# A change to a kernel

A Trainium2 kernel in raw Bass. Each change is traced through the code before it is run; then its result is given, and at the end why.

## The inputs

From the reference program:

~~~python
D_MODEL = 1024
BATCH = 1
SEQ = 256
DEPTH = 2
PLE_DIM = 256
MLA_HEADS = 8
MLA_NOPE = 64
MLA_ROPE = 32
MLA_V = 64
MLA_QK = MLA_NOPE + MLA_ROPE
MLA_Q_LORA = 384
MLA_KV_LORA = 128
ROPE_THETA = 10000.0
Q_BLOCK = 128
FNET_GROUPS = 4
GQA_Q_HEADS = 8
GQA_KV_HEADS = 2
GQA_GROUP = GQA_Q_HEADS // GQA_KV_HEADS
GQA_HEAD_DIM = 64
WINDOW = 128
WIN_BLOCK = 128
FFN_DIM = -(-8 * D_MODEL // (3 * 256)) * 256
RMS_EPS = 1e-6
IN_SPLITS = (MLA_Q_LORA, MLA_KV_LORA, MLA_ROPE,
             GQA_Q_HEADS * GQA_HEAD_DIM, GQA_KV_HEADS * GQA_HEAD_DIM, GQA_KV_HEADS * GQA_HEAD_DIM,
             D_MODEL, D_MODEL, D_MODEL)
IN_COLS = sum(IN_SPLITS)
N_HEADS = 16
HEAD_DIM = 64
ATTN_DIM = N_HEADS * HEAD_DIM
ROT_DIM = HEAD_DIM // 4
ROPE_THETA_2 = 500000.0
D_FF = 2816
FFN_RESIDUAL_WEIGHT = 0.5
N_A_LAYERS = DEPTH // 2
N_B_LAYERS = DEPTH - N_A_LAYERS
DILATION_PAIRS = ((128, 1), (512, 4), (2048, 16))
MOBA_BLOCK = 256
MOBA_TOPK = 3
MOBA_Q_CHUNK = 32
def setup_inputs(seed=0):
    out = dict(first_inputs(seed))
    for name, value in second_inputs(seed + 1).items():
        if name != "x":
            out[name + "_2"] = value
    return out
def setup_inputs(seed=0):
    import zlib
    import numpy as np
    out = dict(_drawn_inputs(seed))
    spreads = {}
    factors = {'mla_q_norm': 3.635,
     'gqa_sink': 5.743,
     'ffn1_norm_2': 8.0,
     'mix_norm_2': 8.0,
     'ffn2_norm_2': 8.0,
     'kv_norm_2': 8.0,
     'final_norm_2': 2.727}
    for name, (base, spread) in spreads.items():
        noise = np.random.default_rng([zlib.crc32(name.encode()), seed]).standard_normal(out[name].shape)
        drawn = base * np.exp(spread * noise) if base else spread * noise
        out[name] = __import__('jax').numpy.asarray(drawn.astype(out[name].dtype))
    for name, factor in factors.items():
        out[name] = (out[name] * factor).astype(out[name].dtype)
    return out
~~~

## The kernel

This version passes the check below. Parts that the changes do not touch are left out, as marked.

~~~python
import math
from contextlib import ExitStack
import numpy as np
import concourse.bass as bass
from concourse import mybir
P = 128
S = 256
T = S // P
D = 1024
DT = D // P
DEPTH = 2
PLE = 256
EPS = 1e-6
H1 = 8
NOPE, ROPE, VD = 64, 32, 64
QK = NOPE + ROPE
# ... lines 17 to 20 left out
FGROUPS = 4
FW = D // FGROUPS
Z_SMALL = LORA + ROPE + H1 * G_HD + 2 * G_KV * G_HD
# ... lines 24 to 26 left out
Z_CUTS = (0, 512, 1024, Z_SMALL)
FFN = 2816
CH = 256
NCH = FFN // CH
H2, HD2, ROT = 16, 64, 16
# ... lines 32 to 35 left out
BIG = 1e30
# ... lines 37 to 53 left out
HF_Z, HF_UQ, HF_UKV, HF_F, HF_GB, HF_BB, HF_GA, HF_BA, HF_GC, HF_BC, HF_OUT, HF_PROJ, HF_DOWN, HF_PG = (
# ... lines 55 to 58 left out
TN_MIX, TN_C, TN_QC, TN_KC, TN_Q, TN_K, TN_HEAD, TN_P, TN_MERGE, TN_FFN, TN_HID, TN_PLE = (
# ... lines 60 to 72 left out
PROBS = 3
# ... lines 74 to 79 left out
    half_done=len(HALF1), turn_done=len(TURN1), score_done=2 * H1, gu_done=2 * NCH, pair_done=H1,
    half_hi=3 * FGROUPS, turn_hi=TURN1.count("v") - 6, pair_hi=H1,
    squared=14, inverse=14, gain_in=48, aux_in=32, silu=2 * NCH,
    h_ready=6, c_ready=2, x_ready=6, e_ready=2, merged=2,
# ... lines 84 to 86 left out
for _c, (_one, _) in CLASSES.items():
# ... lines 88 to 100 left out
    def ffn(gu, hf):
        out = [*plain(1), ("gu_done", gu + 2)]
        for c in range(1, NCH):
            out += [*plain(1), ("gu_done", gu + 2 * c + 2), *plain(1)]
        return [*out, ("half_done", hf + 2)]
# ... lines 106 to 112 left out
    for units, hf in ((4, HF_GA), (2, HF_BA), (4, HF_GC), (2, HF_BC),
                      (4, HF_OUT), (1, HF_PROJ)):
# ... lines 115 to 129 left out
    def at(self, name, n):
        key = {"landed": "landed", "gain_in": "gain_in"}.get(name.rstrip("0123456789"), name)
        per = PER_LAYER[key]
        if self.layer is None:
            v = DEPTH * per + n
        elif n >= 0:
            v = self.layer * per + n
        else:
            assert DEPTH == 2
            v = self.layer * (per + n)
        if self.chunk is not None:
            v = v + self.chunk * PER_CHUNK[key]
        return v if key in BY_DMA else v + BASE
    def read(self, cls, k):
        one, two = CLASSES[cls]
        if self.layer is None and k >= 0:
            return two[k], f"{cls}_read_{two[k]}", two[: k + 1].count(two[k])
        if k >= 0:
            return one[k], f"{cls}_read_{one[k]}", one[: k + 1].count(one[k])
        e = one[len(one) + k]
        return e, f"{cls}_read_{e}", one[: len(one) + k + 1].count(e) - one.count(e)
# ... lines 151 to 157 left out
def two_blocks(nc, A, out):
    ctx = ExitStack()
    with ctx:
        def sb(name, shape, dt=F32):
            return ctx.enter_context(nc.sbuf_tensor(name, shape, dt))
# ... lines 163 to 168 left out
        xs = sb("xs", [P, T, D])
        h = sb("h", [P, T * D])
        act_hi = sb("act_hi", [P, DT, S], F32R)
        act_lo = sb("act_lo", [P, DT, S], F32R)
        gains = sb("gains", [P, 2, D])
        hid = sb("hid", [P, T, CH])
# ... lines 175 to 182 left out
        stat = sb("stat", [P, 16, 2])
# ... lines 184 to 196 left out
        with block1:
            def b1(name, shape, dt=F32):
                return block1.enter_context(nc.sbuf_tensor(name, shape, dt))
# ... lines 200 to 219 left out
        with block2:
            def b2(name, shape, dt=F32):
                return block2.enter_context(nc.sbuf_tensor(name, shape, dt))
# ... lines 223 to 229 left out
        ps = ctx.enter_context(nc.psum_tensor("ps", [P, 8, 512], F32))
        hq = h[:, 0:T * H1 * QK].rearrange("p (t h c) -> p t h c", t=T, h=H1)
        ht = h[:, :].rearrange("p (t n) -> p t n", t=T)
# ... lines 233 to 238 left out
        def sem(name):
            if name not in sems:
                sems[name] = ctx.enter_context(nc.semaphore(name))
            return sems[name]
        counted = [sem(name) for name in PER_LAYER if name not in BY_DMA]
        landed = [sem(f"landed{s}") for s in range(SLOTS)]
        s_in = {n: sem(f"in_{n}") for n in ("x", "pos", "const", "mask", "out")}
# ... lines 246 to 261 left out
        def _(sp):
            w = Place()
            def load(u, parts):
                sp.wait_ge(sem("lo"), w.at("lo", u - SLOTS + 1))
# ... lines 266 to 274 left out
            def ffn_units(u, names, li):
                wg, wu, wd = names
                def gu(u, k0, n0):
                    v = raw[:, u % SLOTS, :].rearrange("p (k g n) -> p k g n", k=4, g=2)
                    parts = []
                    for g, name in enumerate((wg, wu)):
                        src = A[name][bass.ds(li, 1), k0 * P:(k0 + 4) * P, bass.ds(n0, CH)]
                        parts.append((v[:, :, g, :], src.rearrange("a (k p) n -> p (a k) n", p=P)))
                    load(u, parts)
                def down(u, row0):
                    v = u_view(raw, u, 2, D)
                    parts = []
                    for k in range(2):
                        src = A[wd][bass.ds(li, 1), bass.ds(row0 + k * P, P), :]
# ... lines 289 to 307 left out
            with sp.Fori(0, DEPTH) as li:
                w.layer = li
                for c in range(3):
                    n0, cols = Z_CUTS[c], Z_CUTS[c + 1] - Z_CUTS[c]
# ... lines 312 to 314 left out
                for j in range(2):
                    cols = H1 * QK // 2
# ... lines 317 to 361 left out
            def shared(k0, kts, n0, cols):
# ... lines 363 to 384 left out
        def _(pe):
            w = Place()
            def free_before(cls, k):
                _, name, n = w.read(cls, k - 2)
                pe.wait_ge(sem(name), w.at(name, n))
            def was_read(cls, k):
                _, name, n = w.read(cls, k)
                pe.wait_ge(sem(name), w.at(name, n))
            def unit_there(u):
                pe.wait_ge(sem("lo"), w.at("lo", u + 1))
# ... lines 395 to 412 left out
            def rows(k, name, n, src=None, ahead=AHEAD_TWO):
                src = ht if src is None else src
# ... lines 415 to 448 left out
                                last.then_inc(sem("half_done"), 1)
                            elif t == T - 1:
                                last.then_inc(sem("used"), 1)
            def ffn(u, gu, tn, hf, ready, between=None):
# ... lines 453 to 474 left out
                        pe.wait_ge(sem("gu_read_v"), w.at("gu_read_v", n + t + 1))
                        turn(tn + t, lambda j: hid[:, t, j * P:(j + 1) * P], CH // P)
                def down(u, tn, tiles=range(T), start=False, stop=False, between=None):
                    unit_there(u)
                    hi, lo = (tail[:, 0], tail[:, 1]) if stop else (hid_hi, hid_lo)
# ... lines 480 to 493 left out
                            last.then_inc(sem("half_done"), 1)
# ... lines 495 to 522 left out
            def head(i, sc, tn, q, k, v, causal):
                rows = q[0].shape[0]
                def score():
                    free_before("score", sc)
                    for t in range(T):
                        cols = (t + 1) * P if causal else S
# ... lines 529 to 566 left out
            def attend(heads, values, others):
                n = len(heads)
                for s in range(n):
                    if 1 <= s < n - 1:
                        heads[s + 1][0]()
                    if s == 2:
                        was_read("half", values + T - 1)
                    if s == 2 + n // 2:
                        was_read("half", values + 2 * T - 1)
                    if s >= 2:
                        heads[s - 2][2]()
                    if s >= 1:
                        heads[s - 1][1]()
                    if s in others:
                        others[s]()
# ... lines 582 to 596 left out
            def layer1():
                ready, turn_first = rows(TN_MIX, "h_ready", 0, ahead=AHEAD_ONE)
                turn_first(0)
                for c in range(3):
                    cols = Z_CUTS[c + 1] - Z_CUTS[c]
# ... lines 602 to 621 left out
                        last.then_inc(sem("half_done"), 1)
                cols = H1 * QK // 2
# ... lines 624 to 635 left out
                        last.then_inc(sem("half_done"), 1)
# ... lines 637 to 650 left out
                    last.then_inc(sem("half_done"), 1)
# ... lines 652 to 660 left out
                        last.then_inc(sem("half_done"), 1)
# ... lines 662 to 674 left out
                    last.then_inc(sem("half_done"), 1)
# ... lines 676 to 711 left out
                            last.then_inc(sem("half_done"), 1)
# ... lines 713 to 799 left out
            def value_block(c, j, t, hi, lo, steps=None):
                unit, half = u + 2 * c + j, hf + 2 * c + t
# ... lines 802 to 813 left out
                    last.then_inc(sem("half_done"), 1)
# ... lines 815 to 831 left out
                        last.then_inc(sem("half_done"), 1)
# ... lines 833 to 880 left out
            wide_here(o2_hi, o2_lo, ready)
            ready = ffn_here(h_rows(AHEAD_ONE)[0])
            turn_k, last_k = head_turner("k_ready", 2, k2)
            wide_here(act_hi, act_lo, beside({(1, 4 + e): lambda e=e: turn_k(e) for e in range(4)}, ready))
            turn_q, last_q = head_turner("q_ready", 2, q2)
            heads = heads_here(H2)
            ready = mix(heads, H2 // 2, o2_hi, o2_lo, beside_values(turn_q))
# ... lines 888 to 893 stand in the diff
        def _(act):
            w = Place()
            done = [0]
            def split(n):
                for _ in range(n):
                    u = done[0]
                    if w.layer is None and u == len(ENDS2):
                        return
                    act.wait_ge(landed[u % SLOTS], w.at(f"landed{u % SLOTS}", 32 * (u // SLOTS + 1)))
                    if not at_start:
                        name, k = w.end_of(u - SLOTS)
                        act.wait_ge(sem(name), w.at(name, k))
                    words = unit_words(u) if w.layer is not None else UW
                    nc.scalar.activation(whi[:, u % SLOTS, 0:words], raw[:, u % SLOTS, 0:words], ACT.Copy)\
                        .then_inc(sem("hi"), 1)
                    done[0] += 1
            def turned_hi(k, dst, n=4):
                act.wait_ge(sem("turn_done"), w.at("turn_done", k + 1))
                nc.scalar.activation(dst, ps[:, 2 + k % 2, 0:n * P].rearrange("p (j c) -> p j c", j=n),
                                     ACT.Copy).then_inc(sem("turn_hi"), 1)
            def turned_copy(k, dst, n=4, rows=P):
                act.wait_ge(sem("turn_done"), w.at("turn_done", k + 1))
                nc.scalar.activation(dst, ps[0:rows, 2 + k % 2, 0:n * P].rearrange("p (j c) -> p j c", j=n),
                                     ACT.Copy).then_inc(sem("turn_read_a"), 1)
            def turned_rows_hi(k, tiles=range(T), dst=act_hi):
                for t in tiles:
                    for g in range(2):
                        turned_hi(k + 2 * t + g, dst[:, 4 * g:4 * g + 4, t * P:(t + 1) * P])
            def half_there(hf):
                act.wait_ge(sem("half_done"), w.at("half_done", hf + 1))
            def half_bank(hf, banks=1):
                return ps[:, 4 + 2 * (hf % 2):4 + 2 * (hf % 2) + banks, :].rearrange("p b n -> p (b n)")
            def square(n, src):
                words = src.shape[-1]
                act.wait_ge(sem("squared"), w.at("squared", n))
# ... lines 929 to 940 stand in the diff
                def chunk(gu, tn):
                    silu(gu, 0, tn)
                    hidden_hi(tn)
# ... lines 944 to 951 stand in the diff
                with act.Fori(0, NCH - 3) as i:
                    w.chunk = i
                    chunk(gu + 4, tn + 2)
                w.chunk = None
                done[0] += 3 * (NCH - 4)
                last = NCH - 1
                gu, tn = gu + 2 * last, tn + 2 * last
                hidden_hi(tn - T)
                silu(gu, 0, tn - T)
                split(1)
                hidden_hi(tn, (0,), tail[:, 0])
                silu(gu, 1, tn - T)
                split(1)
                hidden_hi(tn, (1,), tail[:, 0])
            def exps(i, scale=None, sink_h=None, causal=False):
                _, nm, sm, _, es = soft_of(i)
                if causal:
                    _, name, k = w.read("score", i)
# ... lines 970 to 974 left out
                for t in range(T):
                    cols = (t + 1) * P if causal else S
                    src = prob[:, i % PROBS, t, 0:cols] if scale is None else ps[:, i % 2, t * S:t * S + cols]
                    last = nc.scalar.activation(prob[:, i % PROBS, t, 0:cols], src, ACT.Exp, bias=nm[:, t:t + 1],
                                                scale=scale or (-1.0 if causal else 1.0),
                                                accum_out=sm[:, t:t + 1])
                last.then_inc(sem("expd" if scale is None else "score_read_a"), 1)
            def probs_turned(sc, tn, causal):
# ... lines 983 to 988 left out
                else:
                    nc.scalar.activation(probT[:, sc % 2, :, :], bank, ACT.Copy).then_inc(sem("turn_read_a"), 1)
            def pair_hi(pair, dst):
                act.wait_ge(sem("pair_done"), w.at("pair_done", pair + 1))
                src = ps[:, 3 if w.layer is None else 5 + 2 * (pair % 2), 0:S]
                nc.scalar.activation(dst, src, ACT.Copy).then_inc(sem("pair_hi"), 1)
            def layer1():
# ... lines 996 to 998 left out
                    act.wait_ge(sem("half_read_v"), w.at("half_read_v", HF_Z + t + 1))
# ... lines 1000 to 1005 left out
                cols = H1 * QK // 2
                for j in range(2):
                    for t in range(T):
                        half_there(HF_UQ + 2 * j + t)
                        nc.scalar.activation(h[:, t * 2 * cols + j * cols:t * 2 * cols + (j + 1) * cols],
                                             half_bank(HF_UQ + 2 * j + t)[:, 0:cols], ACT.Copy)\
                            .then_inc(sem("half_read_a"), 1)
# ... lines 1013 to 1016 left out
                for t in range(T):
                    half_there(HF_UKV + t)
                    kv = half_bank(HF_UKV + t, 2).rearrange("p (h c) -> p h c", h=H1)
                    nc.scalar.activation(kfull[:, t, :, 0:NOPE], kv[:, :, 0:NOPE], ACT.Copy)
                    nc.scalar.activation(v1[:, t, :, :], kv[:, :, NOPE:NOPE + VD], ACT.Copy)\
                        .then_inc(sem("half_read_a"), 1)
                def width_hi(g):
# ... lines 1024 to 1030 stand in the diff
                    nc.scalar.activation(four_hi[:, 2 * g:2 * g + 2, :],
                                         half_bank(hf).rearrange("p (j c) -> p j c", j=2), ACT.Copy)\
                        .then_inc(sem("half_hi"), 1)
# ... lines 1034 to 1043 left out
                def other(x):
# ... lines 1045 to 1052 left out
                        split(1)
                    if x in (1, 3):
                        for t in range(T):
# ... lines 1056 to 1062 stand in the diff
                    head_exps(s + 1)
                    if s >= 1 and s % 2 == 0:
                        pair = (s - 1) // 2
# ... lines 1066 to 1072 left out
                split(1)
                for gate_hf, before in ((HF_GA, ("half_read_v", 6 + 12 + 4)), (HF_GC, ("merged", 2))):
                    split(2)
# ... lines 1076 to 1082 stand in the diff
                        split(2)
                for t in range(T):
                    turned_hi(TN_P + t, hid_hi[:, :, t * P:(t + 1) * P], PLE // P)
                split(1)
                turned_rows_hi(TN_MERGE, (0,))
# ... lines 1088 to 1090 left out
                def copy_proj(t):
                    half_there(HF_PROJ + t)
                    nc.scalar.activation(gate[:, t, :], half_bank(HF_PROJ + t, 2), ACT.Copy)\
                        .then_inc(sem("half_read_a"), 1)
                def square_half(n, hf):
                    half_there(hf)
                    square(n, half_bank(hf, 2))
                def square_x(n, t, ready):
                    act.wait_ge(sem("x_ready"), w.at("x_ready", ready))
                    square(n, xs[:, t, :])
# ... lines 1101 to 1115 stand in the diff
                turned_rows_hi(TN_PLE, (0,))
                split(1)
                turned_rows_hi(TN_PLE, (1,))
                split(2)
                def gate_e(t):
                    half_there(HF_PG + t)
                    nc.scalar.activation(ht[:, t, :], half_bank(HF_PG + t, 2), ACT.Sigmoid)\
                        .then_inc(sem("half_read_a"), 1)
                def square_e(n, t):
                    act.wait_ge(sem("e_ready"), w.at("e_ready", t + 1))
                    square(n, ht[:, t, :])
                gate_e(0)
# ... lines 1128 to 1136 stand in the diff
            for t in range(T):
                act.dma_start(posq[:, t:t + 1], A["positions"][0, t * P:(t + 1) * P].rearrange("(p a) -> p a", a=1))\
                    .then_inc(s_in["pos"], 16)
            act.dma_start(freq[:, :], A["freq1"][0:1, :].partition_broadcast(P).rearrange("p a n -> p (a n)")).then_inc(s_in["pos"], 16)
            act.dma_start(cs2[:, :, :, :], A["trig2"][:, :, :].rearrange("c (t p) n -> p c t n", p=P)).then_inc(s_in["const"], 16)
            act.wait_ge(s_in["x"], 16)
# ... lines 1143 to 1158 left out
            done[0] = SLOTS
            sq, tn, hf, gu, hv = T, 0, 0, 0, 0
# ... lines 1161 to 1174 stand in the diff
                        square_tile(hv - T, t)
# ... lines 1176 to 1184 stand in the diff
                    early()
# ... lines 1186 to 1200 stand in the diff
                    for g in range(2):
                        turned_copy(tn + 2 * t + g, qT2[:, 4 * g:4 * g + 4, t * P:(t + 1) * P])
# ... lines 1203 to 1213 stand in the diff
                    if s in (2, 6, 8, 10, 14):
                        split(1)
                    if s >= 2 and s % 2:
                        pair = (s - 2) // 2
                        pair_hi((sc // 2) + pair, o2_hi[:, pair, :])
# ... lines 1219 to 1253 stand in the diff
        @blk.vector
        def _(dve):
# ... lines 1256 to 1258 left out
            def link(ins):
                ins.then_inc(sem("v_link"), 1)
                links[0] += 1
                dve.wait_ge(sem("v_link"), w.at("v_link", links[0]))
            def split(n):
                for _ in range(n):
                    u = done[0]
                    if w.layer is None and u == len(ENDS2):
                        return
                    dve.wait_ge(sem("hi"), w.at("hi", u + 1))
                    words = unit_words(u) if w.layer is not None else UW
                    nc.vector.tensor_tensor(wlo[:, u % SLOTS, 0:words], raw[:, u % SLOTS, 0:words],
                                            whi[:, u % SLOTS, 0:words].bitcast(F32), ALU.subtract)\
                        .then_inc(sem("lo"), 1)
                    done[0] += 1
            def rest(dst, src, hi):
                return nc.vector.tensor_tensor(dst, src, hi.bitcast(F32), ALU.subtract)
# ... lines 1276 to 1285 left out
            def turned_rows_lo(k, t=None, lo=act_lo, hi=act_hi):
                for tt in range(T) if t is None else (t,):
                    for g in range(2):
                        at = (slice(None), slice(4 * g, 4 * g + 4), slice(tt * P, (tt + 1) * P))
                        turned_lo(k + 2 * tt + g, lo[at], hi[at])
            def half_there(hf):
                dve.wait_ge(sem("half_done"), w.at("half_done", hf + 1))
            def half_bank(hf, banks=1):
                return ps[:, 4 + 2 * (hf % 2):4 + 2 * (hf % 2) + banks, :].rearrange("p b n -> p (b n)")
            def scaled(n, g, dst, src, cols=None):
                dve.wait_ge(sem("inverse"), w.at("inverse", n + 1))
                dve.wait_ge(sem(f"gain_in{g % 2}"), w.at(f"gain_in{g % 2}", 16 * (g // 2 + 1)))
# ... lines 1298 to 1308 stand in the diff
                        turned_lo(tn + t, lo[at], hi[at], CH // P)
                def chunk(gu, tn):
                    times_up(gu, 0)
                    hidden_lo(tn)
# ... lines 1313 to 1320 stand in the diff
                with dve.Fori(0, NCH - 3) as i:
                    w.chunk = i
                    chunk(gu + 4, tn + 2)
                w.chunk = None
                done[0] += 3 * (NCH - 4)
                hi_n[0] += T * (NCH - 4)
                gu, tn = gu + 2 * (NCH - 1), tn + 2 * (NCH - 1)
                hidden_lo(tn - T)
                times_up(gu, 0)
                split(1)
                hidden_lo(tn, (0,), tail[:, 1], tail[:, 0])
                times_up(gu, 1)
# ... lines 1333 to 1339 stand in the diff
                if add is None:
                    link(nc.vector.tensor_reduce(mx, ps[:, i % 2, :].rearrange("p (t n) -> p t n", t=T),
                                                 AX.X, ALU.max))
                    nc.vector.tensor_scalar(nm, mx, -scale, None, ALU.mult).then_inc(sem("shift"), 1)
# ... lines 1344 to 1347 left out
                if sink_h is None:
                    for t in range(T):
                        cols = (t + 1) * P if causal else S
# ... lines 1351 to 1356 left out
                for t in range(T):
                    cols = (t + 1) * P if causal else S
# ... lines 1359 to 1363 left out
                _, name, n = w.read("score", i)
# ... lines 1365 to 1367 left out
            def normalise(i, ready, with_sink=False, causal=False):
                _, _, sm, rs, es = soft_of(i)
# ... lines 1370 to 1373 left out
                for t in range(T):
                    cols = (t + 1) * P if causal else S
# ... lines 1376 to 1378 left out
            def pair_lo(pair, dst, hi):
                dve.wait_ge(sem("pair_hi"), w.at("pair_hi", pair + 1))
                src = ps[:, 3 if w.layer is None else 5 + 2 * (pair % 2), 0:S]
                rest(dst, src, hi).then_inc(sem("pair_read_v"), 1)
            def residual(n, g, hf, t):
                scaled(n, g, ht[:, t, :], half_bank(hf, 2)).then_inc(sem("half_read_v"), 1)
                _, name, k = w.read("half", hf)
# ... lines 1386 to 1394 stand in the diff
                turned_rows_lo(TN_MIX, 1)
                def z_half(c, t):
# ... lines 1397 to 1403 stand in the diff
                z_half(0, 1)
                for t in range(T):
                    scaled(2 + 2 * t, 1, zs[:, t, 0:Q_LORA], zs[:, t, 0:Q_LORA], (0, Q_LORA))
                    scaled(3 + 2 * t, 1, zs[:, t, Q_LORA:LORA], zs[:, t, Q_LORA:LORA], (Q_LORA, LORA))\
# ... lines 1408 to 1422 left out
                def width_lo(g):
                    nonlocal half_hi
# ... lines 1425 to 1431 stand in the diff
                    half_hi += 1
                    dve.wait_ge(sem("half_hi"), w.at("half_hi", half_hi))
                    rest(four_lo[:, 2 * g:2 * g + 2, :],
                         half_bank(HF_F + 3 * g + 2).rearrange("p (j c) -> p j c", j=2),
                         four_hi[:, 2 * g:2 * g + 2, :]).then_inc(sem("half_read_v"), 1)
# ... lines 1437 to 1451 left out
                def other(x):
# ... lines 1453 to 1459 left out
                    for c, t in {5: ((0, 0), (0, 1)), 7: ((1, 0),), 8: ((1, 1),)}.get(x, ()):
                        hf = HF_BB + 2 * c + t
                        half_there(hf)
                        n0 = c * (D // 2)
                        times_gate(ht, t, n0, n0 + D // 2, HF_GB + 2 * c + t, half_bank(hf))
                    if x == 0:
                        done[0] += 2
                        dve.wait_ge(sem("lo"), w.at("lo", done[0]))
                    if x != 7:
                        split(1)
                def times_gate(dst, t, n0, n1, gate_hf, src):
                    _, name, k = w.read("half", gate_hf)
                    dve.wait_ge(sem(name), w.at(name, k))
                    nc.vector.tensor_tensor(dst[:, t, n0:n1], gate[:, t, n0:n1], src, ALU.mult)\
                        .then_inc(sem("half_read_v"), 1)
                head_shifts(0)
                other(0)
                for s in range(heads + 1):
                    head_shifts(s + 1)
                    if s >= 1 and s % 2 == 0:
                        pair = (s - 1) // 2
                        k = pair % (H1 // 2)
                        hi, lo = (co_hi, co_lo) if pair < H1 // 2 else (oc_hi, oc_lo)
# ... lines 1483 to 1486 left out
                def add_branch(t, gate_hf, hf, ready):
                    half_there(hf)
                    times_gate(gate, t, 0, D, gate_hf, half_bank(hf, 2))
                    _, name, k = w.read("half", hf)
# ... lines 1491 to 1501 left out
                add_branch(0, HF_GC, HF_BC, "h_ready")
                turned_rows_lo(TN_MERGE, 0)
                split(1)
                add_branch(1, HF_GC + 1, HF_BC + 1, "h_ready")
                turned_rows_lo(TN_MERGE, 1)
                split(3)
# ... lines 1508 to 1520 stand in the diff
                residual(11, 4, HF_DOWN + 1, 1)
                split(1)
                turned_rows_lo(TN_PLE, 1)
                split(2)
                def embed(t):
                    _, name, k = w.read("half", HF_PG + t)
                    dve.wait_ge(sem(name), w.at(name, k))
                    nc.vector.tensor_tensor(ht[:, t, :], ht[:, t, :], gate[:, t, :], ALU.mult)\
                        .then_inc(sem("e_ready"), 1)
                def add_embedded(n, t):
                    link(scaled(n, 5, ht[:, t, :], ht[:, t, :]))
                    nc.vector.tensor_tensor(xs[:, t, :], xs[:, t, :], ht[:, t, :], ALU.add)\
# ... lines 1533 to 1553 stand in the diff
            n_parts = [0]
            def parts(ins):
                ins.then_inc(s_parts, 1)
                n_parts[0] += 1
            dve.wait_ge(s_in["pos"], 64)
            for src, dst in ((posk[:, :], ki), (posq[:, :], posi)):
# ... lines 1560 to 1580 left out
                assert links[0] == PER_LAYER["v_link"], links
                assert hi_n[0] == PER_LAYER["turn_hi"] + T, hi_n
            w.layer = None
            done[0], links[0], hi_n[0] = SLOTS, 0, T
# ... lines 1585 to 1591 stand in the diff
                    nc.vector.tensor_tensor(xs[:, t, :], xs[:, t, :], half_bank(hf + t, 2), ALU.add)\
                        .then_inc(sem("half_read_v"), 1)
                else:
                    nc.vector.scalar_tensor_tensor(xs[:, t, :], half_bank(hf + t, 2), scale, xs[:, t, :],
                                                   ALU.mult, ALU.add).then_inc(sem("half_read_v"), 1)
            def add_and_norm(scale=None, lo=act_lo, hi=act_hi):
# ... lines 1598 to 1606 stand in the diff
                turned_rows_lo(tn, 1, lo, hi)
# ... lines 1608 to 1614 stand in the diff
                for t in range(T):
                    for g in range(2):
# ... lines 1617 to 1620 left out
            def attend(sc, mask_n):
                nonlocal tn
                dve.wait_ge(s_in["mask"], 16 * mask_n)
                for i in range(H2):
                    head_turns[sc + i] = tn + i
                for s in range(H2 + 3):
                    if s < H2:
                        shifts(sc + s, add=mask, scale=float(HD2) ** -0.5, causal=True)
                    if s >= 4 and s % 2 == 0:
                        pair = (s - 3) // 2
                        pair_lo(sc // 2 + pair, o2_lo[:, pair, :], o2_hi[:, pair, :])
                    if 1 <= s <= H2:
                        normalise(sc + s - 1, ("expd", sc + s), causal=True)
                    if s in (3, 7, 9, 11, 15):
                        split(1)
                tn += H2
# ... lines 1637 to 1666 left out
            for t in range(T):
                if t:
                    add_tile(t, 0.5)
                scaled(n + t, n // 2, ht[:, t, :], xs[:, t, :]).then_inc(sem("result"), 1)
        @blk.gpsimd
        def _(pool):
            w = Place()
            links = [0]
            def link(ins):
                ins.then_inc(sem("g_link"), 1)
                links[0] += 1
                pool.wait_ge(sem("g_link"), w.at("g_link", links[0]))
            def inverse(n):
# ... lines 1680 to 1682 left out
                nc.gpsimd.tensor_tensor(stat[:, c, 1:2], stat[:, c, 1:2], half_pow[:, :], ALU.pow)\
                    .then_inc(sem("inverse"), 1)
            def load_gain(row, slot, after=None):
                if after is not None:
                    pool.wait_ge(sem(after[0]), w.at(*after))
                pool.dma_start(gains[:, slot, :], A["gains"][bass.ds(row, 1), :].partition_broadcast(P)
                               .rearrange("p a n -> p (a n)")).then_inc(sem(f"gain_in{slot}"), 16)
# ... lines 1690 to 1708 left out
            def layer1(li):
# ... lines 1710 to 1716 left out
                pool.wait_ge(sem("half_read_v"), w.at("half_read_v", HF_Z + 6))
# ... lines 1718 to 1724 left out
                pool.wait_ge(sem("half_read_a"), w.at("half_read_a", 4))
# ... lines 1726 to 1740 left out
                            pool.wait_ge(sem("lo"), w.at("lo", u))
                            pool.wait_ge(sem("hi"), w.at("hi", u + 1))
                            nc.gpsimd.tensor_tensor(wlo[:, u % SLOTS, :], raw[:, u % SLOTS, :],
                                                    whi[:, u % SLOTS, :].bitcast(F32), ALU.subtract)\
                                .then_inc(sem("lo"), 1)
# ... lines 1746 to 1794 left out
            for which in range(2):
# ... lines 1796 to 1799 left out
                src = angle
                for part in (part1, part2, part3):
                    table(nc.gpsimd.tensor_scalar(whole, turns_, -part, None, ALU.mult))
                    table(nc.gpsimd.tensor_tensor(near, whole, src, ALU.add))
                    src = near
# ... lines 1805 to 1842 left out
                    pool.wait_ge(sem("half_read_a"), w.at("half_read_a", after - T + t + 1))
# ... lines 1844 to 1865 left out
def host_constants():
# ... lines 1867 to 1870 left out
    half = ROPE // 2
    freq1 = (np.float32(THETA1) ** (-np.arange(half, dtype=np.float32) / np.float32(half)))
    freq1 = freq1.astype(np.float32).reshape(1, half)
    half = ROT // 2
# ... lines 1875 to 1881 left out
    first = np.where(count > 0, np.log(np.maximum(count, 1)) * HD2 ** 0.5, -BIG)
# ... lines 1883 to 1917 left out
~~~

## The check

Each version is built for the chip and then run in the instruction-level simulator with its race detector on. The run must end, and the outputs must be finite and agree with the reference within bounds. A version can fail by a data race, a semaphore race, a deadlock, NaN or inf, wrong values, a read of memory that it has not written, or a refusal by the build. The simulator fills memory that was never written with NaN and refuses most reads of bytes that still belong to an earlier tile.

## Change 1, to the kernel above

~~~diff
--- before.py
+++ after.py
@@ -888,6 +888,9 @@
             ffn_here(ready)
         def stat_of(w, n):
             return n % PER_LAYER["squared"] if w.layer is not None else n
+        def scale_of(w, n):
+            c = stat_of(w, n)
+            return stat[:, c, 1:2]
         def soft_of(i):
             return [soft[:, n, i % 4, :] for n in range(5)]
         @blk.scalar
@@ -929,12 +932,15 @@
                 nc.scalar.activation(junk[:, 0:words], src, ACT.Square, scale=float(words) ** -0.5,
                                      accum_out=stat[:, stat_of(w, n), 0:1])\
                     .then_inc(sem("squared"), 1)
-            def ffn(gu, tn, silu_n):
+            def inverse_there(n):
+                act.wait_ge(sem("inverse"), w.at("inverse", n + 1))
+            def ffn(gu, tn, norm):
                 def silu(gu, t, tn=None):
                     act.wait_ge(sem("gu_done"), w.at("gu_done", gu + t + 1))
                     if tn is not None:
                         act.wait_ge(sem("turn_done"), w.at("turn_done", tn + t + 1))
-                    nc.scalar.activation(hid[:, t, :], ps[:, t, 0:CH], ACT.Silu).then_inc(sem("silu"), 1)
+                    nc.scalar.activation(hid[:, t, :], ps[:, t, 0:CH], ACT.Silu, scale=scale_of(w, norm + t))\
+                        .then_inc(sem("silu"), 1)
                 def hidden_hi(tn, tiles=range(T), dst=hid_hi):
                     for t in tiles:
                         turned_hi(tn + t, dst[:, :, t * P:(t + 1) * P], CH // P)
@@ -944,8 +950,10 @@
                     split(1)
                     silu(gu, 1, tn)
                     split(2)
+                inverse_there(norm)
                 silu(gu, 0)
                 split(1)
+                inverse_there(norm + 1)
                 silu(gu, 1)
                 split(1)
                 chunk(gu + 2, tn)
@@ -1024,7 +1032,8 @@
                     for t in range(T):
                         hf = HF_F + 3 * g + t
                         half_there(hf)
-                        nc.scalar.activation(fa_hi[:, t, :], half_bank(hf), ACT.Copy).then_inc(sem("half_hi"), 1)
+                        nc.scalar.activation(fa_hi[:, t, :], half_bank(hf), ACT.Copy, scale=scale_of(w, t))\
+                            .then_inc(sem("half_hi"), 1)
                 def tokens_hi(g):
                     hf = HF_F + 3 * g + 2
                     half_there(hf)
@@ -1056,7 +1065,7 @@
                             half_there(HF_GB + x - 1 + t)
                             n0 = x // 2 * (D // 2)
                             nc.scalar.activation(gate[:, t, n0:n0 + D // 2], half_bank(HF_GB + x - 1 + t),
-                                                 ACT.Sigmoid).then_inc(sem("half_read_a"), 1)
+                                                 ACT.Sigmoid, scale=scale_of(w, t)).then_inc(sem("half_read_a"), 1)
                 head_exps(0)
                 other(0)
                 for s in range(heads + 1):
@@ -1076,7 +1085,7 @@
                     for t in range(T):
                         half_there(gate_hf + t)
                         act.wait_ge(sem(before[0]), w.at(before[0], before[1] - 1 + t))
-                        nc.scalar.activation(gate[:, t, :], half_bank(gate_hf + t, 2), ACT.Sigmoid)\
+                        nc.scalar.activation(gate[:, t, :], half_bank(gate_hf + t, 2), ACT.Sigmoid, scale=scale_of(w, t))\
                             .then_inc(sem("half_read_a"), 1)
                         split(1)
                     if gate_hf != HF_GC:
@@ -1101,15 +1110,15 @@
                 square_half(6, HF_OUT)
                 split(1)
                 square_half(7, HF_OUT + 1)
+                copy_proj(0)
+                split(1)
                 square_x(8, 0, 1)
-                copy_proj(0)
-                split(1)
-                square_x(9, 1, 2)
                 turned_rows_hi(TN_FFN, (0,))
                 copy_proj(1)
                 split(1)
                 turned_rows_hi(TN_FFN, (1,))
-                ffn(0, TN_HID, 0)
+                square_x(9, 1, 2)
+                ffn(0, TN_HID, 8)
                 square_half(10, HF_DOWN)
                 split(1)
                 square_half(11, HF_DOWN + 1)
@@ -1128,9 +1137,9 @@
                 square_e(12, 0)
                 split(1)
                 gate_e(1)
-                square_x(13, 0, 5)
-                square_e(14, 1)
+                square_e(13, 1)
                 turned_rows_hi(len(TURN1) + TN_MIX, (0,))
+                square_x(14, 0, 5)
                 square_x(15, 1, 6)
                 split(1)
             act.dma_start(posk[:, :], A["positions"][0:1, :].partition_broadcast(P).rearrange("p a n -> p (a n)")).then_inc(s_in["pos"], 16)
@@ -1161,14 +1170,14 @@
             def square_tile(ready, t):
                 act.wait_ge(sem("half_read_v"), w.at("half_read_v", ready + t + 1))
                 square(sq + t, xs[:, t, :])
-            def next_rows(early=0, again=False, dst=act_hi):
+            def next_rows(again=False, dst=act_hi):
                 nonlocal sq, tn
+                turned_rows_hi(tn, (0,), dst)
+                split(1)
                 square_tile(hv - T, 0)
-                split(early)
-                turned_rows_hi(tn, (0,), dst)
+                split(1)
+                turned_rows_hi(tn, (1,), dst)
                 square_tile(hv - T, 1)
-                split(1)
-                turned_rows_hi(tn, (1,), dst)
                 sq, tn = sq + T, tn + 4
                 if again:
                     for t in range(T):
@@ -1176,9 +1185,9 @@
                     sq += T
             def ffn_here():
                 nonlocal tn, hf, gu, hv
-                ffn(gu, tn, 0)
+                ffn(gu, tn, sq - T)
                 tn, hf, gu, hv = tn + 2 * NCH, hf + T, gu + 2 * NCH, hv + T
-            def copy_out(dst, early=None, late=False):
+            def copy_out(dst, norm, early=None, late=False):
                 nonlocal hf
                 split(1)
                 if early is not None:
@@ -1186,15 +1195,16 @@
                 split(1)
                 for t in range(T):
                     half_there(hf + t)
-                    nc.scalar.activation(dst[:, t, :], half_bank(hf + t, 2), ACT.Copy)\
+                    inverse_there(norm + t)
+                    nc.scalar.activation(dst[:, t, :], half_bank(hf + t, 2), ACT.Copy, scale=scale_of(w, norm + t))\
                         .then_inc(sem("half_read_a"), 1)
                     if t == 0 or not late:
                         split(1)
                 hf += T
-            def copy_values(c, t):
+            def copy_values(c, t, norm):
                 half_there(hf + 2 * c + t)
-                nc.scalar.activation(v2[:, t, c * 512:(c + 1) * 512], half_bank(hf + 2 * c + t), ACT.Copy)\
-                    .then_inc(sem("half_read_a"), 1)
+                nc.scalar.activation(v2[:, t, c * 512:(c + 1) * 512], half_bank(hf + 2 * c + t), ACT.Copy,
+                                     scale=scale_of(w, norm + t)).then_inc(sem("half_read_a"), 1)
             def turn_queries(between=0):
                 nonlocal tn
                 for t in range(T):
@@ -1203,11 +1213,11 @@
                     if t == 0:
                         split(between)
                 tn += 4
-            def attend(sc):
+            def attend(sc, norm):
                 nonlocal tn, hf
-                copy_values(0, 0)
+                copy_values(0, 0, norm)
                 exps(sc, causal=True)
-                copy_values(0, 1)
+                copy_values(0, 1, norm)
                 for s in range(1, H2 + 2):
                     if s < H2:
                         exps(sc + s, causal=True)
@@ -1219,35 +1229,36 @@
                     if 1 <= s <= H2:
                         probs_turned(sc + s - 1, tn + s - 1, True)
                     if s in (3, 4):
-                        copy_values(1, s - 3)
+                        copy_values(1, s - 3, norm)
                 tn += H2
                 hf += 2 * T
             turned_rows_hi(tn, (1,))
             tn += 4
             ffn_here()
-            next_rows(early=1)
-            copy_out(q2)
-            copy_out(k2, early=turn_queries)
+            next_rows()
+            copy_out(q2, sq - T)
+            copy_out(k2, sq - T, early=turn_queries)
             tn += 4
             split(1)
-            attend(0)
+            attend(0, sq - T)
             hf, hv = hf + T, hv + T
-            next_rows(early=1)
+            next_rows()
             ffn_here()
-            next_rows(early=1, again=True, dst=o2_hi)
-            copy_out(k2, late=True)
+            next_rows(again=True, dst=o2_hi)
+            shared = sq - 2 * T
+            copy_out(k2, shared, late=True)
             turned_rows_hi(tn, (0,))
             split(1)
             turned_rows_hi(tn, (1,))
             tn += 4
             ffn_here()
-            next_rows(early=1)
+            next_rows()
             tn += 4
-            copy_out(q2)
+            copy_out(q2, sq - T)
             turn_queries(between=1)
-            attend(H2)
+            attend(H2, shared)
             hf, hv = hf + T, hv + T
-            next_rows(early=1)
+            next_rows()
             ffn_here()
             for t in range(T):
                 square_tile(hv - T, t)
@@ -1298,11 +1309,16 @@
                 row = gains[:, g % 2, :] if cols is None else gains[:, g % 2, cols[0]:cols[1]]
                 return nc.vector.scalar_tensor_tensor(dst, src, stat[:, stat_of(w, n), 1:2], row,
                                                       ALU.mult, ALU.mult)
-            def ffn(gu, tn, first=None):
+            def gained(g, dst, src):
+                dve.wait_ge(sem(f"gain_in{g % 2}"), w.at(f"gain_in{g % 2}", 16 * (g // 2 + 1)))
+                return nc.vector.tensor_tensor(dst, src, gains[:, g % 2, :], ALU.mult)
+            def inverse_there(n):
+                dve.wait_ge(sem("inverse"), w.at("inverse", n + 1))
+            def ffn(gu, tn, norm, first=None):
                 def times_up(gu, t):
                     dve.wait_ge(sem("silu"), w.at("silu", gu + t + 1))
-                    nc.vector.tensor_tensor(hid[:, t, :], hid[:, t, :], ps[:, t, CH:2 * CH], ALU.mult)\
-                        .then_inc(sem("gu_read_v"), 1)
+                    nc.vector.scalar_tensor_tensor(hid[:, t, :], ps[:, t, CH:2 * CH], scale_of(w, norm + t),
+                                                   hid[:, t, :], ALU.mult, ALU.mult).then_inc(sem("gu_read_v"), 1)
                 def hidden_lo(tn, tiles=range(T), lo=hid_lo, hi=hid_hi):
                     for t in tiles:
                         at = (slice(None), slice(None), slice(t * P, (t + 1) * P))
@@ -1313,8 +1329,10 @@
                     split(1)
                     times_up(gu, 1)
                     split(2)
+                inverse_there(norm)
                 times_up(gu, 0)
                 split(1)
+                inverse_there(norm + 1)
                 times_up(gu, 1)
                 split(1)
                 chunk(gu + 2, tn)
@@ -1333,7 +1351,8 @@
                 if first is not None:
                     first()
                 hidden_lo(tn, (1,), tail[:, 1], tail[:, 0])
-                split(1)
+                if first is None:
+                    split(1)
             def shifts(i, add=None, scale=1.0, sink_h=None, causal=False):
                 mx, nm, _, _, _ = soft_of(i)
                 dve.wait_ge(sem("score_done"), w.at("score_done", i + 1))
@@ -1386,9 +1405,9 @@
                 dve.wait_ge(sem(name), w.at(name, k))
                 nc.vector.tensor_tensor(xs[:, t, :], xs[:, t, :], ht[:, t, :], ALU.add)\
                     .then_inc(sem("x_ready"), 1)
-            def norm_x(n, g, t, ready):
+            def norm_x(g, t, ready):
                 dve.wait_ge(sem("x_ready"), w.at("x_ready", ready))
-                scaled(n, g, ht[:, t, :], xs[:, t, :]).then_inc(sem("h_ready"), 1)
+                gained(g, ht[:, t, :], xs[:, t, :]).then_inc(sem("h_ready"), 1)
             def layer1():
                 nonlocal half_hi
                 half_hi = 0
@@ -1397,7 +1416,10 @@
                     hf = HF_Z + 2 * c + t
                     n0, cols = Z_CUTS[c], Z_CUTS[c + 1] - Z_CUTS[c]
                     half_there(hf)
-                    nc.vector.tensor_copy(zs[:, t, n0:n0 + cols], half_bank(hf)[:, 0:cols])\
+                    if c == 0:
+                        inverse_there(t)
+                    nc.vector.tensor_scalar(zs[:, t, n0:n0 + cols], half_bank(hf)[:, 0:cols], scale_of(w, t), None,
+                                            ALU.mult)\
                         .then_inc(sem("half_read_v"), 1)
                 z_half(0, 0)
                 split(1)
@@ -1425,7 +1447,8 @@
                     for t in range(T):
                         half_hi += 1
                         dve.wait_ge(sem("half_hi"), w.at("half_hi", half_hi))
-                        rest(fa_lo[:, t, :], half_bank(HF_F + 3 * g + t), fa_hi[:, t, :])\
+                        nc.vector.scalar_tensor_tensor(fa_lo[:, t, :], half_bank(HF_F + 3 * g + t), scale_of(w, t),
+                                                       fa_hi[:, t, :].bitcast(F32), ALU.mult, ALU.subtract)\
                             .then_inc(sem("half_read_v"), 1)
                 def tokens_lo(g):
                     nonlocal half_hi
@@ -1508,13 +1531,13 @@
                 residual(6, 2, HF_OUT, 0)
                 split(1)
                 residual(7, 2, HF_OUT + 1, 1)
-                norm_x(8, 3, 0, 1)
+                norm_x(3, 0, 1)
                 turned_rows_lo(TN_FFN, 0)
                 split(1)
-                norm_x(9, 3, 1, 2)
+                norm_x(3, 1, 2)
                 split(1)
                 turned_rows_lo(TN_FFN, 1)
-                ffn(0, TN_HID)
+                ffn(0, TN_HID, 8)
                 residual(10, 4, HF_DOWN, 0)
                 turned_rows_lo(TN_PLE, 0)
                 split(1)
@@ -1533,21 +1556,22 @@
                         .then_inc(sem("x_ready"), 1)
                 embed(0)
                 add_embedded(12, 0)
+                norm_x(6, 0, 5)
                 embed(1)
-                norm_x(13, 6, 0, 5)
-                link(scaled(14, 5, ht[:, 1, :], ht[:, 1, :]))
+                link(scaled(13, 5, ht[:, 1, :], ht[:, 1, :]))
                 turned_rows_lo(len(TURN1) + TN_MIX, 0)
                 nc.vector.tensor_tensor(xs[:, 1, :], xs[:, 1, :], ht[:, 1, :], ALU.add)\
                     .then_inc(sem("x_ready"), 1)
                 split(1)
-                norm_x(15, 6, 1, 6)
+                norm_x(6, 1, 6)
                 split(1)
             def turn_of(i):
                 return TN_HEAD + i if w.layer is not None else head_turns[i]
             half_hi = 0
             w.layer = 0
+            dve.wait_ge(s_in["x"], 16)
             for t in range(T):
-                scaled(t, 0, ht[:, t, :], xs[:, t, :]).then_inc(sem("h_ready"), 1)
+                gained(0, ht[:, t, :], xs[:, t, :]).then_inc(sem("h_ready"), 1)
             split(1)
             turned_rows_lo(TN_MIX, 0)
             split(2)
@@ -1585,7 +1609,7 @@
             n, tn, hf, gu = T, 0, 0, 0
             head_turns = {}
             def norm_tile(t):
-                scaled(n + t, n // 2, ht[:, t, :], xs[:, t, :]).then_inc(sem("h_ready"), 1)
+                gained(n // 2, ht[:, t, :], xs[:, t, :]).then_inc(sem("h_ready"), 1)
             def add_tile(t, scale):
                 half_there(hf + t)
                 if scale is None:
@@ -1598,9 +1622,11 @@
                 nonlocal n, tn, hf
                 if scale is None:
                     add_tile(0, scale)
-                norm_tile(0)
+                    norm_tile(0)
+                else:
+                    split(1)
+                turned_rows_lo(tn, 0, lo, hi)
                 add_tile(1, scale)
-                turned_rows_lo(tn, 0, lo, hi)
                 split(1)
                 norm_tile(1)
                 split(1)
@@ -1608,7 +1634,11 @@
                 n, tn, hf = n + T, tn + 4, hf + T
             def ffn_here():
                 nonlocal tn, gu
-                ffn(gu, tn, lambda: add_tile(0, 0.5))
+                def first_tile():
+                    add_tile(0, 0.5)
+                    if n // 2 < 7:
+                        norm_tile(0)
+                ffn(gu, tn, n - T, first_tile)
                 tn, gu = tn + 2 * NCH, gu + 2 * NCH
             def turn_keys(between=0):
                 nonlocal tn
~~~

### Trace

1. The hunks in order.
- New `scale_of(w, n)` names `stat[:, c, 1:2]`.
- ACT `ffn`: `norm` parameter, `inverse_there`, Silu scaled; touches `stat`, `hid`, banks 0 and 1.
- ACT `width_hi` and the three gate Sigmoids: per-row scale from slots 0 and 1.
- ACT layer tail: `copy_proj` and the squares reordered, with `square_x(9)` later; numbers 13 and 14 swapped.
- ACT `next_rows`, `copy_out`, `copy_values`, `attend`: squares later, scale on the copies.
- DVE: `gained` (gain only, waits on `gain_in`), `times_up` with scale, final `split` conditional.
- DVE `norm_x`, `z_half`, `width_lo`: gain only before the matmul, inverse after it.
- DVE layer tail and start: numbers 13/14 swapped, `norm_x(6, 0, 5)` earlier, wait on `s_in["x"]`.
- DVE block 2: `norm_tile` uses `gained`; `add_and_norm` reordered; `first_tile` adds and norms tile 0 inside `ffn`.

2. Arithmetic. A per-row inverse commutes with a right-hand matmul. `z_half` scales all of z, `width_hi` and `width_lo` form scale·psum and scale·psum minus hi, the gates scale inside Sigmoid, and the FFN uses Silu(s·g)·(s·u). In block 2, q, k and v are scaled at the copy. The lines are consistent.

3. Is each stat index right? In block 1, `stat_of` is n % 14. Numbers 2..15 are squared per layer; 14 and 15 fall in slots 0 and 1, which `scale_of(w, t)` reads in the next layer. The swap now gives e the numbers 12 and 13, and x the numbers 14 and 15. In block 2 `sq` starts at 2: the first FFN uses 0; mix 2; FFN 4; the `again` pair is 6 and 8, so `sq` = 10, `shared` = 6, and the FFN uses 8; then 10 for q, 12 for the FFN, and 14, 15 for the result. All are below 16 slots. This closes.

4. Are the inverses written before the moved reads? `z_half(0, t)` calls `inverse_there(t)`. ACT in layer1 waits on `half_read_v` at `HF_Z + t + 1`, which follows the `z_half` work that waited on the inverse. Both `ffn` bodies wait on `norm` and `norm + 1`. `copy_out` waits before each copy, and `copy_values` follows `copy_out` with the same norm (6 for the shared one). This closes.

5. Operand legality. `times_up` has one PSUM tensor (`ps[:, t, CH:2*CH]`), one SBUF tensor and a pointer scalar. `width_lo` has the same form. The Trainium skill's PSUM page allows one PSUM tensor input per VectorE instruction and does not count pointer scalars. An ACTIVATE takes a per-partition scale. Nothing printed refuses these.

6. Do the square moves stall anything? Turning tile 0 in block 2 now needs `h_ready`, and `gained` has no inverse wait, so ACT may turn before it squares. PE, DVE and ACT then have no cycle in the printed part: the inverse is asked for only at `ffn` or `copy_out`, after both squares are issued. The pool's order of `inverse` and `load_gain` is partly left out; the printed `inverse` order by number still matches ACT's order of squares. No cycle found.

7. Block 1 readiness of xs for the gain-only multiply. `norm_x` keeps `dve.wait_ge(sem("x_ready"), w.at("x_ready", ready))`. At the tail, `norm_x(6, 0, 5)` follows `add_embedded(12, 0)`, whose addition to xs increments `x_ready`, and the wait for 5 is on that increment. Its write to `ht[:, 0, :]` follows `scaled(12, ...)`, which waited for inverse 12 and so for `square_e(12, 0)`, and the xs addition that reads the same row is covered by the wait for 5. The first use now has `dve.wait_ge(s_in["x"], 16)`. This closes.

8. Block 2 readiness of xs. What orders `norm_tile` behind `add_tile`? The writer is
`nc.vector.scalar_tensor_tensor(xs[:, t, :], half_bank(hf + t, 2), scale, xs[:, t, :], ...).then_inc(sem("half_read_v"), 1)`.
The reader is now `gained(n // 2, ht[:, t, :], xs[:, t, :])`, whose only wait is `dve.wait_ge(sem(f"gain_in{g % 2}"), ...)`.
Before the change `scaled` waited on `inverse` n + t + 1. ACT's `square_tile` waits on `half_read_v` at `ready + t + 1`, the pool's inverse follows `squared`, so that wait implied the addition had completed. With the inverse wait gone, so is this chain.

9. First trip by hand. In block 2's first `ffn_here`, n = 2, tile 0. `first_tile` runs `add_tile(0, 0.5)`: wait on `half_done`, write `xs[:, 0, :]`, 1024 words per partition. Since 2 // 2 = 1 < 7, `norm_tile(0)` follows at once: wait for `gain_in1` at 16 above its block 1 count, then read `xs[:, 0, :]`. No DVE instruction and no `half_read_v` wait lies between.

10. Could the gain wait cover it? The gain of row 1 goes into slot 1, and its load has to be free of the slot's previous reader. The pool's load lines for block 2 are left out. For the load to order this read, it would have to wait for this very `add_tile(0)`, which a prefetch behind the previous use of the slot has no need to do.

11. Could queue order cover it? The Trainium skill's VectorE page says that the DRAIN does not make a same-engine read-after-write safe, and that a stale tail was measured without a semaphore. The kernel holds to that: `link` waits on `v_link` between dependent DVE instructions, `residual` waits on its `half_read_v` increment before the addition, and `norm_x` waits on `x_ready`. Only `norm_tile` has no such wait.

12. Other trips. After attention `add_and_norm()` with `scale` None runs `add_tile(0)` then `norm_tile(0)` directly: same gap. For tile 1, `add_tile(1, scale)`, `split(1)`, `norm_tile(1)`: `split` waits on `hi`, an ACT increment for a weight slot that does not depend on this addition. It adds an intervening DVE instruction but no semaphore edge. The final result rows still use `scaled` and keep the inverse wait.

13. The `split` dropped with `first` given is repaid by `split(1)` in the `else` arm of `add_and_norm`. For the last FFN no such arm runs; `split` returns there once `done[0]` equals `len(ENDS2)`, a count not printed. It is weaker than step 8's finding.

14. Weighing. Values, stat slots and operands hold. The unordered write and read of `xs[:, 0, :]` on the Vector queue occurs on every schedule at the first FFN end of block 2, and repeats later. The forecast is that the race detector reports it, before any value comparison.

Verdict before the run: it fails with a data race (chance of passing: 7 in 100).

### Result

The version failed with a data race.

~~~text
RaceCondition: Single-core race (core 0)
READ(xs) without proper synchronization with prior op WRITE(xs) which is DVE instruction #733, but this READ is only synchronized with DVE instructions through #731.
Prior Instruction I-9435 : DVE TensorScalarPtr wait:S[half_done]>=98 out=[dt.float32@xs_set:[[2048, 128], [1, 1024]]] in=[dt.float32@ps_set+2048:[[4096, 128], [1, 1024]], 0.5, dt.float32@xs_set:[[2048, 128], [1, 1024]]] op0=AluOpType.mult reverse0=False op1=AluOpType.add reverse1=False apply_transpose=False is_tensor_scalar_addr=False is_scalar_tensor_tensor=True is_tensor_tensor_scan=False negate_second_output=False  update:S[half_read_v]++1
Current Instruction I-9437 : DVE TensorTensor wait:S[gain_in1]>=112 out=[dt.float32@h_set:[[2048, 128], [1, 1024]]] in=[dt.float32@xs_set:[[2048, 128], [1, 1024]], dt.float32@gains_set+1024:[[2048, 128], [1, 1024]]] op=AluOpType.mult  update:S[h_ready]++1
~~~

## Trying a fix

Steps 8 and 9 found this fault. I-9435 is `add_tile(0, 0.5)` (#733, `half_read_v`); I-9437 is `norm_tile(0)`, waiting only for `gain_in1` at 112 and ordered only through #731. Waiting in `norm_tile` for the newest addition's `half_read_v` also mends step 12's places.

~~~diff
--- before.py
+++ after.py
@@ -1609,7 +1609,10 @@
             n, tn, hf, gu = T, 0, 0, 0
             head_turns = {}
+            n_added = [0]
             def norm_tile(t):
+                dve.wait_ge(sem("half_read_v"), w.at("half_read_v", n_added[0]))
                 gained(n // 2, ht[:, t, :], xs[:, t, :]).then_inc(sem("h_ready"), 1)
             def add_tile(t, scale):
+                n_added[0] += 1
                 half_there(hf + t)
                 if scale is None:
~~~

Every printed `norm_tile` follows the `add_tile` of its own tile with no other addition between, so the count names that write. ACT's `square_tile` uses the same count from `hv`, which suggests that only additions raise `half_read_v` in block 2. The wait is on an earlier DVE increment and adds no cycle. The left-out pool gain loads or the moved `split` may still hide a second fault, but none is visible. Chance of passing: 82 in 100.

The patched version passed the check.

The run confirms that the race is gone, with values within bounds; the patched version was not run on a chip. The patch cures the fault: the wait sits between each printed addition and the `norm_tile` read that follows it. It keeps every part of the change. That only additions raise `half_read_v` in block 2 remains a guess at left-out lines, which the pass agrees with.

## Why change 1 failed

The rule that decides the case is that Vector queue order does not make a write visible to the next read; the Trainium skill's VectorE page says so, and the check enforces it.

Before the change, `scaled` waited on `inverse`. Pool's `inverse` follows `squared` (read from the data flow, since its wait is in left-out lines), and `square_tile` waits on `half_read_v`, so the addition had completed before `xs` was read.

On a chip the page calls for a semaphore here. Its measured stale cases are a [P,1] operand and a read that starts at the tail, while this read starts at the head of 1024 words, so actual damage is unclear (not run).

The trace in hindsight. Step 8 decided it. Step 9 named the exact first trip, and its "16 above" recounts as 96 + 16 = 112. Step 11 supplied the rule.

Step 6 has two slips, neither of which touches the race. It speaks of "the printed `inverse` order by number", but the Pool's calls of `inverse` are left out, so that order could not be read. It also says that the inverse is asked for only at `ffn` or `copy_out`, after both squares are issued; the result rows at the end of block 2 still ask for it through `scaled`, tile 0 before `add_tile(1, 0.5)`. Step 10 guessed about Pool's gain load; the message confirms that it gives no order.

The pairs in step 12 lie later and were not reported. The patched version adds the wait for both tiles. Step 13's dropped `split(1)` is still absent from block 2's FFN in the patched version, so for this check it is no fault.

To carry over. When a change takes a wait on another engine's result out of a Vector instruction, list what that wait carried indirectly, and check that each operand written earlier on the same queue still has, between its write and the read, a semaphore wait that proves the write complete, or an explicit drain.
